# A change to a kernel

A Trainium2 kernel in Tile. Each change is traced through the code before it is run; then its result is given, and at the end why.

## The inputs

From the reference program:

~~~python
D_MODEL = 2048
BATCH = 1
SEQ = 256
DEPTH = 1
N_MEM = 256
EPS = 1e-5
D_MIX = D_MODEL
D_A = D_MIX // 2
D_B = D_MIX - D_A
CHUNK = 128
A_GROUPS = 8
A_GROUP_DIM = D_A // A_GROUPS
HEAD_DIM = 64
B_Q_HEADS = D_B // HEAD_DIM
B_KV_HEADS = 2
B_GROUP = B_Q_HEADS // B_KV_HEADS
WINDOW = 128
BLOCK = 128
X_HEADS = 4
X_HEAD_DIM = D_MODEL // X_HEADS
D_FF = 5632
IN_COLS = 2 * D_A + D_B + 2 * B_KV_HEADS * HEAD_DIM
NEG = -1e30
kernel_name = "hybrid_sgu_swa_sink_macaron_layer"
_drawn_inputs = setup_inputs
def setup_inputs(seed: int = 0) -> dict:
    key = jax.random.key(seed)
    ks = jax.random.split(key, 32)
    L, D, F = DEPTH, D_MODEL, D_FF
    def nrm(k, shape, scale):
        return jax.random.normal(k, shape, dtype=jnp.float32) * scale
    def gain(k, shape):
        return 1.0 + 0.05 * jax.random.normal(k, shape, dtype=jnp.float32)
    return {
        "x": nrm(ks[0], (BATCH, SEQ, D), 1.0),
        "mem": nrm(ks[1], (BATCH, N_MEM, D), 1.0),
        "g_ffn1": gain(ks[2], (L, D)),
        "w1_gate": nrm(ks[3], (L, D, F), D ** -0.5),
        "w1_up": nrm(ks[4], (L, D, F), D ** -0.5),
        "w1_down": nrm(ks[5], (L, F, D), F ** -0.5),
        "g_mix": gain(ks[6], (L, D)),
        "w_in": nrm(ks[7], (L, D, IN_COLS), D ** -0.5),
        "g_v": gain(ks[8], (L, D_A)),
        "w_s": nrm(ks[9], (L, A_GROUPS, CHUNK, CHUNK), 0.5 * CHUNK ** -0.5),
        "b_s": 1.0 + 0.1 * jax.random.normal(ks[10], (L, A_GROUPS, CHUNK), dtype=jnp.float32),
        "sinks": nrm(ks[11], (L, B_Q_HEADS), 0.5),
        "g_a_out": gain(ks[12], (L, D_A)),
        "g_b_out": gain(ks[13], (L, D_B)),
        "w_out": nrm(ks[14], (L, D_MIX, D), D_MIX ** -0.5),
        "g_x": gain(ks[15], (L, D)),
        "g_mem": gain(ks[16], (L, D)),
        "w_xq": nrm(ks[17], (L, D, D), D ** -0.5),
        "w_xkv": nrm(ks[18], (L, D, 2 * D), D ** -0.5),
        "w_xo": nrm(ks[19], (L, D, D), D ** -0.5),
        "g_ffn2": gain(ks[20], (L, D)),
        "w2_gate": nrm(ks[21], (L, D, F), D ** -0.5),
        "w2_up": nrm(ks[22], (L, D, F), D ** -0.5),
        "w2_down": nrm(ks[23], (L, F, D), F ** -0.5),
        "g_final": gain(ks[24], (D,)),
    }
def setup_inputs(seed=0):
    import zlib
    import numpy as np
    out = dict(_drawn_inputs(seed))
    spreads = {}
    factors = {'g_v': 7.448, 'sinks': 4.316, 'g_x': 8.0, 'g_mem': 8.0, 'g_ffn2': 3.952}
    for name, (base, spread) in spreads.items():
        noise = np.random.default_rng([zlib.crc32(name.encode()), seed]).standard_normal(out[name].shape)
        drawn = base * np.exp(spread * noise) if base else spread * noise
        out[name] = __import__('jax').numpy.asarray(drawn.astype(out[name].dtype))
    for name, factor in factors.items():
        out[name] = (out[name] * factor).astype(out[name].dtype)
    return out
~~~

## The kernel

This version passes the check below. Parts that the changes do not touch are left out, as marked.

~~~python
from contextlib import ExitStack
import concourse.bass as bass
import concourse.tile as tile
from concourse import mybir
from concourse.masks import make_identity
from concourse._compat import with_exitstack
F32 = mybir.dt.float32
F32R = mybir.dt.float32r
AF = mybir.ActivationFunctionType
ALU = mybir.AluOpType
AX = mybir.AxisListType
P = 128
T = 256
TB = 2
D = 2048
DA = 1024
# ... lines 17 to 19 left out
NG = D // 512
G_FFN1, G_MIX, G_X, G_MEM, G_FFN2, G_Y, B_S = 0, 16, 32, 48, 64, 80, 96
N_SMALL = 104
@with_exitstack
def layer_kernel(
# ... lines 25 to 29 left out
    memT: bass.AP,
    small: bass.AP,
    rows: bass.AP,
    sinks: bass.AP,
    wsT: bass.AP,
    w1_gu: bass.AP,
    w1_down: bass.AP,
    w_in: bass.AP,
    w_in_kv: bass.AP,
    w_out: bass.AP,
    w_xq: bass.AP,
    w_xkv: bass.AP,
    w_xo: bass.AP,
    w2_gu: bass.AP,
    w2_down: bass.AP,
# ... lines 45 to 50 stand in the diff
    mid = ctx.enter_context(tc.tile_pool(name="mid", bufs=12))
    tmp = ctx.enter_context(tc.tile_pool(name="tmp", bufs=7))
    tiny = ctx.enter_context(tc.tile_pool(name="tiny", bufs=4))
    acc = ctx.enter_context(tc.tile_pool(name="acc", bufs=4, space=bass.MemoryType.PSUM))
    trp = ctx.enter_context(tc.tile_pool(name="trp", bufs=4, space=bass.MemoryType.PSUM))
    uid = [0]
    def nm(s):
        uid[0] += 1
        return f"{s}_{uid[0]}"
    def m4(s):
        return mid.tile([P, 1024], F32, tag="m4", name=nm(s))
    def s2(s):
        return tmp.tile([P, 512], F32, tag="s2", name=nm(s))
    def bank(s):
        return trp.tile([P, 512], F32, tag="tr", name=nm(s))
    warm = const.tile([P, P], F32, name="warm")
    nc.vector.memset(warm, 0.0)
    nc.scalar.copy(tiny.tile([P, 1], F32, tag="warmed", name="warmed"), warm[:, :1])
# ... lines 69 to 71 left out
    ident = const.tile([P, P], F32, name="ident")
    make_identity(nc, ident)
    sm = const.tile([P, N_SMALL], F32, name="sm")
# ... lines 75 to 81 left out
    nc.gpsimd.affine_select(
        out=band[:, :P], in_=band[:, :P], compare_op=ALU.is_gt, fill=NEG,
        base=0, pattern=[[1, P]], channel_multiplier=-1,
    )
    nc.gpsimd.affine_select(
        out=band[:, P:], in_=band[:, P:], compare_op=ALU.is_ge, fill=NEG,
        base=0, pattern=[[-1, P]], channel_multiplier=1,
    )
    h = const.tile([P, TB, D], F32, name="h")
    def rstd_of(parts, n, width, nt=TB):
        ss = tiny.tile([P, nt], F32, tag="ss", name=nm("ss"))
        if n > 1:
            nc.vector.tensor_reduce(out=ss, in_=parts, axis=AX.X, op=ALU.add)
        else:
            ss = parts.rearrange("p t n -> p (t n)")
        ms = tiny.tile([P, nt], F32, tag="ms", name=nm("ms"))
        nc.vector.tensor_scalar(ms, ss, 1.0 / width, EPS, op0=ALU.mult, op1=ALU.add)
        rs = tiny.tile([P, nt], F32, tag="rs", name=nm("rs"), bufs=8)
        nc.gpsimd.tensor_tensor(rs, ms, mhalf[:, :nt], ALU.pow)
        return rs
    def square_into(parts_ap, src, width):
        junk = s2("junk")
        nc.scalar.activation(junk[:, :width], src, AF.Square, accum_out=parts_ap)
    def split_scaled(hi, lo, src, g):
        nc.scalar.activation(hi, src, AF.Copy, scale=g)
# ... lines 107 to 109 left out
    def split(hi, lo, src):
        nc.scalar.copy(hi, src)
        nc.vector.tensor_tensor(lo, src, hi.bitcast(F32), ALU.subtract)
# ... lines 113 to 124 left out
    class Pair:
        def __init__(self, s, kind, base=None):
            self.kind = kind
            self.base = base or form(s)
            if kind == "S":
                self.sums = form(s)
            elif kind == "C":
                if not shared:
                    shared.append(form(s))
                    self.sums = [t[:, :2, :] for t in shared[0]]
                else:
                    self.sums = [t[:, 2:, :] for t in shared.pop()]
        def __getitem__(self, name):
            names, part = BASE[self.kind], self.base
            if name not in names:
                names, part = SUMS[self.kind], self.sums
            i = names.index(name)
            return part[0][:, i, :], part[1][:, i, :]
    def fill(s, p, raw):
        f = s2(s + "f").rearrange("p (k t) -> p k t", k=4)
        n = 1 if p.kind == "S" else 0
        if p.kind == "C":
            f = f[:, :2, :]
            nc.vector.tensor_tensor(f, raw[:, 0:2, :], raw[:, 2:4, :], ALU.subtract)
        elif p.kind == "S":
            nc.vector.tensor_tensor(
                f[:, 0:2, :], raw[:, 0:1, :].to_broadcast([P, 2, P]), raw[:, 1:3, :], ALU.subtract
            )
        split(p.base[0][:, n:, :], p.base[1][:, n:, :], raw[:, n:, :])
        if p.kind == "S":
            nc.vector.tensor_tensor(f[:, 2, :], raw[:, 1, :], f[:, 1, :], ALU.subtract)
            nc.vector.tensor_tensor(f[:, 3, :], raw[:, 3, :], f[:, 2, :], ALU.subtract)
        if p.kind != "N":
            split(p.sums[0], p.sums[1], f)
    def laid(kind, k, tb):
        return BASE[kind].index(f"A{tb + 1}{k + 1}")
    def transposed(s, kind, src):
        ps = bank(s).rearrange("p (k t) -> p k t", k=4)
        for k in range(2):
            for tb in range(TB):
                nc.tensor.transpose(ps[:, laid(kind, k, tb), :], src(tb, k), ident)
        return ps
    def row_tile(kind, v, k):
        return v[:, k::2, :] if kind == "C" else v[:, 2 * k:2 * k + 2, :]
    def pair_from_rows(s, kind, src, gcol):
        ps = transposed(s, kind, src)
        p = Pair(s, kind)
        if kind != "N":
            raw = s2(s + "r").rearrange("p (k t) -> p k t", k=4)
        for k in range(2):
            g = sm[:, gcol + k:gcol + k + 1]
            if kind == "N":
                hi, lo = [row_tile("N", t, k) for t in p.base]
                split_scaled(hi, lo, row_tile("N", ps, k), g)
            else:
                nc.scalar.activation(row_tile(kind, raw, k), row_tile(kind, ps, k), AF.Copy, scale=g)
        if kind != "N":
            fill(s, p, raw)
        return p
    def pair_from_dram(s, srcT, i, gcol, base=None):
        raw = s2(s + "r").rearrange("p (k t) -> p k t", k=2)
        nc.sync.dma_start(raw, srcT[i * T:(i + 1) * T, :].rearrange("(k p) t -> p k t", p=P))
        p = Pair(s, "N", base)
        for k in range(2):
            c = gcol + 2 * i + k
            hi, lo = [row_tile("N", t, k) for t in p.base]
            split_scaled(hi, lo, raw[:, k, :].rearrange("p (b t) -> p b t", b=2), sm[:, c:c + 1])
        return p
# ... lines 193 to 216 left out
    def load(s, w, kind, pieces):
        raw = stream.tile([P, 4, 512], F32, tag="raw", name=nm(s + "w"), bufs=3)
        wh = stream.tile([P, 4, 512], F32R, tag="wh", name=nm(s + "wh"))
# ... lines 220 to 235 left out
        elif pieces:
            for i in pieces:
                nc.sync.dma_start(raw[:, i, :], w[:, i, :])
                split(wh[:, i, :], wl[:, i, :], raw[:, i, :])
        else:
            nc.sync.dma_start(raw, w)
            split(wh, wl, raw)
        return b
    class Unit:
        def __init__(self, s, kinds, late=("P1", "Q6", "Q7", "R")):
            self.s = s
            self.late = late if "S" in kinds else ()
            self.kinds = kinds
            self.left = {}
            for kind in kinds:
                for name, *terms in PRODUCTS[kind]:
                    self.left[name] = self.left.get(name, 0) + 3 * len(terms)
            self.begun = set()
# ... lines 254 to 293 stand in the diff
        ps = [acc.tile([P, 512], F32, tag="acc", name=nm(s)) for _ in range(TB)]
        for c in range(2):
            raw = stream.tile([P, 8, 256], F32, tag="raw", name=nm(s + "w"), bufs=3)
            wh = stream.tile([P, 8, 256], F32R, tag="wh", name=nm(s + "wh"))
            wl = stream.tile([P, 8, 256], F32R, tag="wl", name=nm(s + "wl"))
# ... lines 299 to 305 stand in the diff
                        nc.tensor.matmul(
                            ps[tb][:, :256], x, y[:, k, :],
                            start=c + k + i == 0, stop=c == 1 and k == 7 and i == 2,
                        )
        return ps
    KINDS = "CCSCSCSC"
    KINDS_O = "NSNSNSNN"
    KINDS_X = "NNNNSNSN"
    KINDS_D = "NNNNSNNN" + "NSNSNSN" + "NSNNNNN"
    def adds(s, c, j0, on_block=None):
        def hb(tb, j):
            return h[:, tb, (j0 + j) * 512:(j0 + j + 1) * 512]
        def add(into, src, tb, j, op=ALU.add):
            nc.vector.scalar_tensor_tensor(
                out=into, in0=src, scalar=c, in1=hb(tb, j), op0=ALU.mult, op1=op
            )
        def early(u):
# ... lines 323 to 332 left out
            def rest():
                nc.vector.tensor_tensor(hb(0, 0), hb(0, 0), p1, ALU.add)
                nc.vector.tensor_tensor(hb(0, 1), hb(0, 1), v, ALU.add)
                nc.vector.tensor_tensor(hb(1, 1), hb(1, 1), z, ALU.add)
                nc.vector.tensor_tensor(hb(1, 0), hb(1, 0), z, ALU.subtract)
            if on_block is None:
                later.append((2, rest))
            else:
                later.append((0, rest))
        def late(u):
            for name, tb, j in BLOCKS:
                add(hb(tb, j), u[name], tb, j)
                if on_block is not None:
                    on_block(j0 + j, tb)
        return early, late
    def added_unit(s, w, cb, pairs, on_block, kinds=KINDS_O, late=("P1", "Q6", "Q7", "R")):
        u = Unit(s, kinds, late)
        early, end = adds(s, 1.0, 2 * cb, on_block)
# ... lines 351 to 357 stand in the diff
        acts = [None] * 22
# ... lines 359 to 371 stand in the diff
                nc.vector.tensor_tensor(sg[1], up, sg[1], ALU.mult)
            else:
                nc.vector.scalar_tensor_tensor(
                    out=sg[1], in0=up, scalar=r[:, tb:tb + 1], in1=sg[1], op0=ALU.mult, op1=ALU.mult
# ... lines 376 to 383 stand in the diff
                p1, v, z = s2(s + "p1"), s2(s + "v"), s2(s + "z")
                nc.scalar.copy(p1, u["P1"])
                nc.vector.tensor_tensor(v, u["Q6"], p1, ALU.subtract)
                nc.vector.tensor_tensor(z, u["Q7"], v, ALU.add)
                got.update(p1=p1, v=v, z=z)
            def late(u):
                r = rs()
                p1, v, z = got["p1"], got["v"], got["z"]
                c22 = s2(s + "u")
                nc.vector.tensor_tensor(p1, u["P2"], p1, ALU.add)
                nc.vector.tensor_tensor(c22, u["Q5"], z, ALU.add)
                nc.vector.tensor_tensor(v, u["Q5"], v, ALU.add)
                nc.vector.tensor_tensor(v, u["Q3"], v, ALU.add)
# ... lines 397 to 401 left out
            for i in range(8):
                if c == 10 and i > 1:
                    inner(i - 2)
                push(
                    u, i, wgu[i, c], lambda i=i: get(i),
                    lambda i=i: early(u) if i == 6 else late(u) if i == 7 else None,
                )
        def plain_gu_unit():
            pairs_, prep, rs0 = first
            u = Unit(s + "g", "N" * 8)
            def late():
                r = rs0()
                sg = [s2(s + "sg") for _ in range(TB)]
                for tb, (g, up) in enumerate((("P2", "Q3"), ("Q4", "R"))):
                    gated(u[up], (u[g], sg[tb]), r, tb)
                rows_done(0, sg)
# ... lines 418 to 424 stand in the diff
            plain_gu_unit()
        for c in range(0 if first is None else 1, 11):
            gu_unit(c)
        spans = ((0, 8), (8, 15), (15, 22))
        turns = [[i for q in parts for i in range(*spans[q])] for parts in ((0,), (0, 1), (1, 2), (2,))]
        seq = [i for t in turns for i in t]
        at = 0
        for n, idx in enumerate(turns):
            half = n % 2
            kinds = "".join(KINDS_D[i] for i in idx)
            u = Unit(s + "d", kinds)
            early, late = adds(s + "d", 0.5, 2 * half, on_block if n > 1 else None)
            for q, i in enumerate(idx):
# ... lines 438 to 446 left out
    def next_norm(s, gcol, kinds="NNNNNNNN"):
        mixed = "S" in kinds
        parts = tiny.tile([P, TB, NG], F32, tag="parts", name=nm("parts"))
        pairs = [None] * 8
        done = [0] * NG
        st = {}
        def on_block(j, tb):
            square_into(parts[:, tb, j:j + 1], h[:, tb, j * 512:(j + 1) * 512], 512)
            done[j] += 1
            if not mixed:
                if done[j] == TB:
                    make(j, lambda tb, c: h[:, tb, c:c + P])
            elif j < 2:
                if done[0] + done[1] == 2 * TB:
                    st["est"] = rstd_of(parts[:, :, :2], 2, 1024)
                    for i in range(2):
                        scaled(i)
            elif done[j] == TB:
                scaled(j)
        def scaled(j):
            r = m4(s + "s").rearrange("p (b c) -> p b c", b=TB)
            for tb in range(TB):
                nc.scalar.activation(
                    r[:, tb], h[:, tb, j * 512:(j + 1) * 512], AF.Copy, scale=st["est"][:, tb:tb + 1]
# ... lines 471 to 480 stand in the diff
            return st["rs"]
        return pairs, on_block, rs
    def rstd_left(parts, est):
        ss = tiny.tile([P, TB], F32, tag="ss", name=nm("ss"))
        nc.vector.tensor_reduce(out=ss, in_=parts, axis=AX.X, op=ALU.add)
        ms = tiny.tile([P, TB], F32, tag="ms", name=nm("ms"))
        nc.vector.tensor_scalar(ms, ss, 1.0 / D, EPS, op0=ALU.mult, op1=ALU.add)
        nc.vector.tensor_tensor(ms, ms, est, ALU.mult)
        nc.vector.tensor_tensor(ms, ms, est, ALU.mult)
        rs = tiny.tile([P, TB], F32, tag="rs", name=nm("rs"), bufs=8)
        nc.gpsimd.tensor_tensor(rs, ms, mhalf, ALU.pow)
        return rs
    n0 = []
    n1 = [None] * 8
    parts1 = tiny.tile([P, TB, NG], F32, tag="parts", name=nm("parts"))
    rs1 = []
    def prep1(i):
        if i % 2 == 0:
            quad = [
                mid.tile([P, 2, 4, P], F32R, tag="m4", name=nm("n0" + t)) for t in ("h", "l")
            ]
            for q in range(2):
                n0.append(pair_from_dram("n0", xT, i + q, G_FFN1, [t[:, q] for t in quad]))
        if i in (1, 2):
            for j in (2 * i - 2, 2 * i - 1):
                hj = h[:, :, j * 512:(j + 1) * 512]
                nc.sync.dma_start(hj, x[:, j * 512:(j + 1) * 512].rearrange("(b p) d -> p b d", p=P))
                for tb in range(TB):
                    square_into(parts1[:, tb, j:j + 1], hj[:, tb, :], 512)
        if i == 3:
            rs1.append(rstd_of(parts1, NG, D))
        if i >= 4:
            j = i - 4
            r = m4("n1s").rearrange("p (b c) -> p b c", b=TB)
            for tb in range(TB):
# ... lines 516 to 533 stand in the diff
        for tb in range(TB):
# ... lines 535 to 540 stand in the diff
        k2 = s2("kd")[:, :256].rearrange("p (g a d) -> p g a d", g=2, a=2)
        src = pkv[tb][:, :P].rearrange("p (g d) -> p g d", g=2)
        for dup in range(2):
            nc.vector.tensor_scalar_mul(k2[:, :, dup, :], src, rs2[:, tb:tb + 1])
        v2 = const.tile([P, P], F32, name=f"vv{tb}")
# ... lines 546 to 633 stand in the diff
            for q0 in [b + par for par in range(2) for b in range(0, 8, 2 * per)]:
                hs = slice(q0, q0 + 2 * per - 1, 2)
                ps = bank("sc")
                pv = ps.rearrange("p (a s) -> p a s", a=per)
                for a in range(per):
                    hd = half * 8 + q0 + 2 * a
                    r = (hd % 2) * 64
                    nc.tensor.matmul(
                        pv[:, a, :],
                        qT[hd // 8][r:r + 64, (hd // 2) % 4, n * P:(n + 1) * P],
                        kT[r:r + 64, hd // 8, T - span if n else 0:T if n else P],
                        start=True, stop=True,
                    )
                sc = s2("scs")
                sv = sc.rearrange("p (a s) -> p a s", a=per)
                bnd = band[:, 256 - span:].unsqueeze(1).to_broadcast([P, per, span])
                nc.vector.scalar_tensor_tensor(
                    out=sv, in0=pv, scalar=0.125, in1=bnd, op0=ALU.mult, op1=ALU.add
                )
                mx = tiny.tile([P, 4], F32, tag="mx", name=nm("mx"))
                nc.vector.tensor_reduce(out=mx[:, :per], in_=sv, axis=AX.X, op=ALU.max)
                sk = snk[:, half * 8 + q0:half * 8 + q0 + 2 * per - 1:2]
                nc.vector.tensor_tensor(mx[:, :per], mx[:, :per], sk, ALU.max)
                nc.vector.tensor_tensor(esk[:, hs], sk, mx[:, :per], ALU.subtract)
                nmx = tiny.tile([P, 4], F32, tag="nmx", name=nm("nmx"))
                nc.vector.tensor_scalar_mul(nmx[:, :per], mx[:, :per], -1.0)
                for a in range(per):
                    nc.scalar.activation(
# ... lines 662 to 667 stand in the diff
                        at = (a * ns + b) * P
                        nc.tensor.transpose(
                            pt[:, at:at + P], sv[:, a, b * P:(b + 1) * P], ident
# ... lines 671 to 676 stand in the diff
                        nc.tensor.matmul(
                            po[:, (q0 + 2 * a) * 64:(q0 + 2 * a + 1) * 64],
                            pts[:, at:at + P],
                            vv[b][:, half * 64:(half + 1) * 64],
                            start=b == 0, stop=b == ns - 1,
                        )
# ... lines 683 to 694 stand in the diff
        for name, tb, j in BLOCKS:
# ... lines 696 to 713 stand in the diff
        hi, lo = m4r(s), m4r(s)
        split(hi, lo, src)
        return hi, lo
    def rows_scaled(s, ps, rs):
        out_ = [[s2(s) for _ in range(TB)] for _ in range(2)]
# ... lines 719 to 769 stand in the diff
            passes = [(q[:, k, tb * P:(tb + 1) * P], m[:, k, :])
                      for k in range(4) for q, m in ((qh, kh), (qh, kl), (ql, kh))]
            products(pv[:, tb, :], passes)
        mx = tiny.tile([P, TB], F32, tag="xmx", name=nm("xmx"))
        nc.vector.tensor_reduce(out=mx, in_=pv, axis=AX.X, op=ALU.max)
        nc.vector.tensor_scalar_mul(mx, mx, -XS)
        pr = s2("pr").rearrange("p (b m) -> p b m", b=2)
        den = tiny.tile([P, TB], F32, tag="xden", name=nm("xden"))
        for tb in range(TB):
            nc.scalar.activation(
                pr[:, tb, :], pv[:, tb, :], AF.Exp, bias=mx[:, tb:tb + 1], scale=XS,
                accum_out=den[:, tb:tb + 1],
            )
# ... lines 783 to 790 stand in the diff
                    ptv[:, b, tb * P:(tb + 1) * P], pr[:, tb, b * P:(b + 1) * P], ident
                )
        ph, pl = [
            tmp.tile([P, 512], F32R, tag="s2", name=nm("xpTs")).rearrange("p (b t) -> p b t", b=2)
# ... lines 795 to 801 stand in the diff
                dt_ = 2 * half + i
                passes = [(m[:, b, dt_ * P:(dt_ + 1) * P], p[:, b, :])
                          for b in range(2) for m, p in ((vh, ph), (vh, pl), (vl, ph))]
# ... lines 805 to 823 stand in the diff
    for j in range(2):
        g = m4("gf")
        nc.gpsimd.dma_start(g, rows[1:2, j * 1024:(j + 1) * 1024].to_broadcast([P, 1024]))
        gf.append(g)
    partsf = [tiny.tile([P, NG], F32, tag="partsf", name=nm("partsf")) for _ in range(TB)]
    hg = [[None] * NG for _ in range(TB)]
    def on_final(j, tb):
        hb = h[:, tb, j * 512:(j + 1) * 512]
        square_into(partsf[tb][:, j:j + 1], hb, 512)
        hg[tb][j] = s2("hg")
# ... lines 834 to 840 stand in the diff
            o = hg[tb][i]
            if i == 1 or i > tb + 2:
                nc.scalar.activation(o, o, AF.Copy, scale=rsf)
            else:
                nc.vector.tensor_scalar_mul(o, o, rsf)
            nc.sync.dma_start(out[tb * P:(tb + 1) * P, i * 512:(i + 1) * 512], o)
def kernel(**inputs):
    import numpy as np
    import concourse.bacc as bacc
    from concourse.bass_utils import run_bass_kernel_spmd
    a = {k: np.asarray(v) for k, v in inputs.items()}
    def cols(g):
        return g.reshape(-1, P).T
    x = a["x"].reshape(T, D)
    mem = a["mem"].reshape(T, D)
# ... lines 856 to 860 left out
    rows = np.zeros((2, D), a["g_final"].dtype)
    rows[0, :DA] = a["g_v"][0]
    rows[1] = a["g_final"]
# ... lines 864 to 886 left out
    for f in ("w1", "w2"):
        arrays[f + "_gu"] = quads(a[f + "_gate"][0], a[f + "_up"][0])
        arrays[f + "_down"] = halves(a[f + "_down"][0])
        if f == "w1":
            arrays["w_in"] = halves(a["w_in"][0][:, :3 * DA])
            arrays["w_in_kv"] = chunks(a["w_in"][0][:, 3 * DA:], 256)
            for w in ("w_out", "w_xq", "w_xkv", "w_xo"):
                arrays[w] = halves(a[w][0])
    arrays = {f"in_{k}": np.ascontiguousarray(v) for k, v in arrays.items()}
    nc = bacc.Bacc(
        "TRN2", target_bir_lowering=False, num_devices=1, dynamic_dma_scratch_size=2048
    )
    args = [
        nc.dram_tensor(k, v.shape, mybir.dt.from_np(v.dtype), kind="ExternalInput").ap()
# ... lines 901 to 907 stand in the diff
~~~

## The check

Each version is built for the chip and then run in the instruction-level simulator with its race detector on. The run must end, and the outputs must be finite and agree with the reference within bounds. A version can fail by a data race, a semaphore race, a deadlock, NaN or inf, wrong values, a read of memory that it has not written, or a refusal by the build. The simulator fills memory that was never written with NaN and refuses most reads of bytes that still belong to an earlier tile. Tile gives a tile its slot at its first write; tiles of one tag take their slots in the order in which the code first writes them, while other ready work may be reordered; a deadlock over slots is found when the kernel is built.

## Change 1, to the kernel above

~~~diff
--- before.py
+++ after.py
@@ -45,6 +45,7 @@
     out: bass.AP,
 ):
     nc = tc.nc
+    ctx.enter_context(tc.manual_schedule(engines={mybir.EngineType.PE}))
     const = ctx.enter_context(tc.tile_pool(name="const", bufs=1))
     stream = ctx.enter_context(tc.tile_pool(name="stream", bufs=2))
     fp = ctx.enter_context(tc.tile_pool(name="fp", bufs=14))
@@ -254,40 +255,71 @@
             self.banks = {}
         def __getitem__(self, name):
             return self.banks[name]
-        def multiply(self, p, b):
+        def multiply(self, p, b, by_bank):
+            steps, behind = [], []
             for name, *terms in PRODUCTS[p.kind]:
                 if name not in self.banks:
                     pool, tag = (trp, "tr") if name in self.late else (acc, "acc")
                     self.banks[name] = pool.tile([P, 512], F32, tag=tag, name=nm(self.s + name))
                 for an, bn in terms:
                     (ah, al), (bh, bl) = p[an], b[bn]
-                    for x, y in ((ah, bh), (al, bh), (ah, bl)):
-                        self.left[name] -= 1
-                        nc.tensor.matmul(
-                            self.banks[name], x, y,
-                            start=name not in self.begun, stop=self.left[name] == 0,
-                        )
-                        self.begun.add(name)
+                    steps += [(name, ah, bh), (name, al, bh)]
+                    last = steps if by_bank or (p.kind == "S" and bn[0] == "B") else behind
+                    last.append((name, ah, bl))
+            for n, (name, x, y) in enumerate(steps + behind):
+                self.left[name] -= 1
+                nc.tensor.matmul(
+                    self.banks[name], x, y, start=name not in self.begun, stop=self.left[name] == 0
+                )
+                self.begun.add(name)
+                if n % 6 == 5:
+                    side_step()
+    side = []
+    now = [0]
+    held = [False]
+    def side_add(gen):
+        side.append([now[0], gen])
+    def side_run(item):
+        try:
+            item[0] = now[0] + next(item[1])
+        except StopIteration:
+            side.remove(item)
+    def side_step():
+        now[0] += 1
+        if not held[0]:
+            for item in side:
+                if item[0] <= now[0]:
+                    side_run(item)
+                    return
+    def until(done):
+        while not done():
+            side_run(side[0])
+    def have(pairs, i):
+        until(lambda: pairs[i] is not None)
+        return pairs[i]
     pending = []
     later = []
     def flush():
         while pending:
-            u, p, b, post = pending.pop(0)
-            u.multiply(p(), b)
+            u, i, p, b, post = pending.pop(0)
+            if "R" in u.late and "S" in u.kinds:
+                held[0] = u.kinds.index("S") <= i <= u.kinds.rindex("S")
+            u.multiply(p(), b, i in (0, len(u.kinds) - 1))
+            held[0] = False
             if post is not None:
                 post()
     def push(u, i, w, p, post=None, pieces=None):
         b = load(u.s, w, u.kinds[i], pieces)
         flush()
-        pending.append((u, p, b, post))
+        pending.append((u, i, p, b, post))
         for n, f in [x for x in later if x[0] == 0]:
             f()
         later[:] = [(n - 1, f) for n, f in later if n]
     BLOCKS = (("P2", 0, 0), ("Q3", 0, 1), ("R", 1, 1), ("Q4", 1, 0))
     def unit(s, w, cb, pairs):
-        u = Unit(s, "N" * len(pairs))
-        for i, p in enumerate(pairs):
-            push(u, i, w[i, cb], lambda p=p: p)
+        u = Unit(s, "N" * 8)
+        for i in range(8):
+            push(u, i, w[i, cb], lambda i=i: have(pairs, i))
         flush()
         return {(tb, j): u[name] for name, tb, j in BLOCKS}
     def narrow_unit(s, w, pairs):
@@ -299,7 +331,8 @@
             nc.sync.dma_start(raw, w[c, 0])
             split(wh, wl, raw)
             for k in range(8):
-                p = pairs[(c * 8 + k) // 2]
+                p = have(pairs, (c * 8 + k) // 2)
+                side_step()
                 for tb in range(TB):
                     hi, lo = p[f"A{tb + 1}{k % 2 + 1}"]
                     for i, (x, y) in enumerate(((hi, wh), (lo, wh), (hi, wl))):
@@ -351,7 +384,7 @@
         last = len(kinds) - 1
         for i in range(len(kinds)):
             push(
-                u, i, w[i, cb], lambda i=i: pairs[i],
+                u, i, w[i, cb], lambda i=i: have(pairs, i),
                 lambda i=i: early(u) if i == kinds.rindex("S") else end(u) if i == last else None,
             )
     def ffn(s, get, rs, wgu, wd, on_block, first=None):
@@ -359,13 +392,16 @@
         pairs = [None] * 22
         def rows_done(c, rows_):
             a = m4(s + "a").rearrange("p (q k t) -> p q k t", q=2, k=4)
-            for q in range(2):
-                ps = transposed(
-                    s + "a", KINDS_D[2 * c + q],
-                    lambda tb, k: rows_[tb][:, (2 * q + k) * P:(2 * q + k + 1) * P],
-                )
-                nc.scalar.copy(a[:, q], ps)
-                acts[2 * c + q] = a[:, q]
+            def work():
+                for q in range(2):
+                    yield 6 if q == 0 else 1
+                    ps = transposed(
+                        s + "a", KINDS_D[2 * c + q],
+                        lambda tb, k: rows_[tb][:, (2 * q + k) * P:(2 * q + k + 1) * P],
+                    )
+                    nc.scalar.copy(a[:, q], ps)
+                    acts[2 * c + q] = a[:, q]
+            side_add(work())
         def gated(up, sg, r, tb):
             nc.scalar.activation(sg[1], sg[0], AF.Silu, scale=1.0 if r is None else r[:, tb:tb + 1])
             if r is None:
@@ -376,8 +412,9 @@
                 )
         def inner(i):
             if pairs[i] is None:
+                raw = have(acts, i)
                 pairs[i] = Pair(s + "a", KINDS_D[i])
-                fill(s + "a", pairs[i], acts[i])
+                fill(s + "a", pairs[i], raw)
         def gu_unit(c):
             got = {}
             def early(u):
@@ -418,7 +455,7 @@
             for i in range(8):
                 prep(i)
                 push(
-                    u, i, wgu[i, 0], lambda i=i: pairs_[i], late if i == 7 else None,
+                    u, i, wgu[i, 0], lambda i=i: have(pairs_, i), late if i == 7 else None,
                     pieces=(1, 3, 0, 2) if i == 0 else None,
                 )
         if first is not None:
@@ -471,10 +508,13 @@
                 )
             make(j, lambda tb, c: r[:, tb, c - j * 512:c - j * 512 + P])
         def make(j, src):
-            for i in (2 * j, 2 * j + 1):
-                pairs[i] = pair_from_rows(
-                    s, kinds[i], lambda tb, k: src(tb, (2 * i + k) * P), gcol + 2 * i
-                )
+            def work():
+                for i in (2 * j, 2 * j + 1):
+                    yield 4 if i % 2 == 0 and mixed else 1
+                    pairs[i] = pair_from_rows(
+                        s, kinds[i], lambda tb, k: src(tb, (2 * i + k) * P), gcol + 2 * i
+                    )
+            side_add(work())
         def rs():
             if "rs" not in st:
                 st["rs"] = rstd_left(parts, st["est"]) if mixed else rstd_of(parts, NG, D)
@@ -516,18 +556,20 @@
                 nc.scalar.activation(
                     r[:, tb], h[:, tb, j * 512:(j + 1) * 512], AF.Copy, scale=rs1[0][:, tb:tb + 1]
                 )
-            for q in range(2):
-                n1[2 * j + q] = pair_from_rows(
-                    "n1", KINDS[2 * j + q],
-                    lambda tb, k: r[:, tb, (2 * q + k) * P:(2 * q + k + 1) * P],
-                    G_FFN1 + 4 * j + 2 * q,
-                )
+            def work():
+                for q in range(2):
+                    yield 3 if q == 0 else 1
+                    n1[2 * j + q] = pair_from_rows(
+                        "n1", KINDS[2 * j + q],
+                        lambda tb, k: r[:, tb, (2 * q + k) * P:(2 * q + k + 1) * P],
+                        G_FFN1 + 4 * j + 2 * q,
+                    )
+            side_add(work())
     n2, on2, rs2_ = next_norm("n2", G_MIX)
     ffn(
-        "f1", lambda i: n1[i], lambda: None, w1_gu, w1_down, on2,
+        "f1", lambda i: have(n1, i), lambda: None, w1_gu, w1_down, on2,
         first=(n0, prep1, lambda: rs1[0]),
     )
-    rs2 = rs2_()
     mT = []
     partsm = tiny.tile([P, TB, NG], F32, tag="parts", name=nm("parts"))
     def mem_squares(j):
@@ -535,6 +577,30 @@
             mr = s2("mr")
             nc.gpsimd.dma_start(mr, mem[tb * P:(tb + 1) * P, j * 512:(j + 1) * 512])
             square_into(partsm[:, tb, j:j + 1], mr, 512)
+    qs = [m4("qs") for _ in range(TB)]
+    qT = [None] * 2
+    pq = unit("q", w_in, 2, n2)
+    rs2 = rs2_()
+    for name, tb, j in BLOCKS:
+        nc.scalar.activation(
+            qs[tb][:, j * 512:(j + 1) * 512], pq[tb, j], AF.Copy, scale=rs2[:, tb:tb + 1]
+        )
+    def queries():
+        for j in range(2):
+            qt = m4("qT").rearrange("p (c t) -> p c t", c=4)
+            for c in range(0, 4, 2):
+                yield 1
+                pt = bank("qTp")
+                for i in range(2):
+                    for tb in range(TB):
+                        col = (j * 4 + c + i) * P
+                        nc.tensor.transpose(
+                            pt[:, (i * TB + tb) * P:(i * TB + tb + 1) * P],
+                            qs[tb][:, col:col + P], ident,
+                        )
+                nc.scalar.copy(qt[:, c:c + 2, :], pt.rearrange("p (c t) -> p c t", c=2))
+            qT[j] = qt
+    side_add(queries())
     pkv = narrow_unit("kv", w_in_kv, n2)
     kd, vv = [], []
     for tb in range(TB):
@@ -546,88 +612,29 @@
         nc.vector.tensor_scalar_mul(v2, pkv[tb][:, P:256], rs2[:, tb:tb + 1])
         kd.append(k2)
         vv.append(v2)
-    kT = s2("kT").rearrange("p (g t) -> p g t", g=2)
-    pk = bank("kTp")
-    for g in range(2):
-        for tb in range(TB):
-            nc.tensor.transpose(
-                pk[:, (g * TB + tb) * P:(g * TB + tb + 1) * P],
-                kd[tb][:, g, :, :].rearrange("p a d -> p (a d)"), ident,
-            )
-    nc.vector.tensor_copy(kT.rearrange("p g t -> p (g t)"), pk)
-    qs = [m4("qs") for _ in range(TB)]
-    qT = []
-    pq = unit("q", w_in, 2, n2)
-    for name, tb, j in BLOCKS:
-        nc.scalar.activation(
-            qs[tb][:, j * 512:(j + 1) * 512], pq[tb, j], AF.Copy, scale=rs2[:, tb:tb + 1]
-        )
-    for j in range(2):
-        qt = m4("qT").rearrange("p (c t) -> p c t", c=4)
-        for c in range(0, 4, 2):
-            pt = bank("qTp")
-            for i in range(2):
-                for tb in range(TB):
-                    col = (j * 4 + c + i) * P
-                    nc.tensor.transpose(
-                        pt[:, (i * TB + tb) * P:(i * TB + tb + 1) * P],
-                        qs[tb][:, col:col + P], ident,
-                    )
-            nc.scalar.copy(qt[:, c:c + 2, :], pt.rearrange("p (c t) -> p c t", c=2))
-        qT.append(qt)
-        mem_squares(j)
-    wst = m4("wst")
-    nc.gpsimd.dma_start(wst, wsT)
-    wsv = wst.rearrange("p (g t) -> p g t", g=8)
-    nc.gpsimd.affine_select(
-        out=wsv, in_=wsv, compare_op=ALU.is_ge, fill=0.0,
-        base=0, pattern=[[0, 8], [1, P]], channel_multiplier=-1,
-    )
-    gv = m4("gv")
-    nc.gpsimd.dma_start(gv, rows[0:1, :DA].to_broadcast([P, DA]))
-    v = [m4("v") for _ in range(TB)]
-    partsv = tiny.tile([P, TB, 2], F32, tag="partsv", name="partsv")
-    pv_ = unit("v", w_in, 1, n2)
-    for j in range(2):
-        mem_squares(2 + j)
-    for name, tb, j in BLOCKS:
-        vb = v[tb][:, j * 512:(j + 1) * 512]
-        nc.scalar.activation(vb, pv_[tb, j], AF.Gelu, scale=rs2[:, tb:tb + 1])
-        square_into(partsv[:, tb, j:j + 1], vb, 512)
-    rsv = rstd_of(partsv, 2, DA)
-    for tb in range(TB):
-        nc.vector.scalar_tensor_tensor(
-            out=v[tb], in0=v[tb], scalar=rsv[:, tb:tb + 1], in1=gv, op0=ALU.mult, op1=ALU.mult
-        )
-    ya = [m4("u") for _ in range(TB)]
-    partsa = tiny.tile([P, TB, 2], F32, tag="partsa", name="partsa")
-    pu = unit("u", w_in, 0, n2)
-    mT += [pair_from_dram("mT", memT, i, G_MEM) for i in range(8)]
-    for name, tb, j in BLOCKS:
-        ub = ya[tb][:, j * 512:(j + 1) * 512]
-        nc.scalar.activation(ub, pu[tb, j], AF.Gelu, scale=rs2[:, tb:tb + 1])
-        psv = bank("sv")
-        for i in range(4):
-            g = j * 4 + i
-            nc.tensor.matmul(
-                psv[:, i * P:(i + 1) * P], wsv[:, g, :], v[tb][:, g * P:(g + 1) * P],
-                start=True, stop=True,
-            )
-        for i in range(4):
-            g = j * 4 + i
-            blk = ub[:, i * P:(i + 1) * P]
-            nc.vector.scalar_tensor_tensor(
-                out=blk, in0=psv[:, i * P:(i + 1) * P], scalar=sm[:, B_S + g:B_S + g + 1],
-                in1=blk, op0=ALU.add, op1=ALU.mult,
-            )
-        square_into(partsa[:, tb, j:j + 1], ub, 512)
-    rsm = rstd_of(partsm, NG, D)
+    kT = const.tile([P, 2, T], F32, name="kT")
+    def keys():
+        yield 3
+        pk = bank("kTp")
+        for g in range(2):
+            for tb in range(TB):
+                nc.tensor.transpose(
+                    pk[:, (g * TB + tb) * P:(g * TB + tb + 1) * P],
+                    kd[tb][:, g, :, :].rearrange("p a d -> p (a d)"), ident,
+                )
+        nc.vector.tensor_copy(kT.rearrange("p g t -> p (g t)"), pk)
+    side_add(keys())
     yb = [m4("yb") for _ in range(TB)]
-    for n in range(TB):
-        ns = n + 1
-        per = 4 // ns
-        span = P * ns
-        for half in range(2):
+    partsb = tiny.tile([P, TB, 2], F32, tag="partsb", name="partsb")
+    attended = []
+    def attend(lane):
+        yield 6 + 3 * lane
+        until(lambda: qT[1] is not None)
+        for n in range(TB):
+            half = lane
+            ns = n + 1
+            per = 4 // ns
+            span = P * ns
             po = bank("wop")
             den = tiny.tile([P, 8], F32, tag="den", name=nm("den"))
             esk = tiny.tile([P, 8], F32, tag="esk", name=nm("esk"))
@@ -662,6 +669,7 @@
                         sv[:, a, :], sv[:, a, :], AF.Exp, bias=nmx[:, a:a + 1],
                         accum_out=den[:, q0 + 2 * a:q0 + 2 * a + 1],
                     )
+                yield 6
                 pt = bank("pT")
                 for a in range(per):
                     for b in range(ns):
@@ -671,6 +679,7 @@
                         )
                 pts = s2("pTs")
                 nc.vector.tensor_copy(pts, pt)
+                yield 3
                 for a in range(per):
                     for b in range(ns):
                         at = (a * ns + b) * P
@@ -683,12 +692,88 @@
             nc.scalar.activation(esk, esk, AF.Exp)
             nc.vector.tensor_tensor(den, den, esk, ALU.add)
             nc.vector.reciprocal(den, den)
+            ybh = yb[n][:, half * 512:(half + 1) * 512]
             nc.vector.tensor_tensor(
-                yb[n][:, half * 512:(half + 1) * 512].rearrange("p (a d) -> p a d", a=8),
+                ybh.rearrange("p (a d) -> p a d", a=8),
                 po.rearrange("p (a d) -> p a d", a=8),
                 den.unsqueeze(2).to_broadcast([P, 8, 64]),
                 ALU.mult,
             )
+            square_into(partsb[:, n, half:half + 1], ybh, 512)
+            attended.append(n)
+    for lane in range(2):
+        side_add(attend(lane))
+    wst = m4("wst")
+    nc.gpsimd.dma_start(wst, wsT)
+    wsv = wst.rearrange("p (g t) -> p g t", g=8)
+    nc.gpsimd.affine_select(
+        out=wsv, in_=wsv, compare_op=ALU.is_ge, fill=0.0,
+        base=0, pattern=[[0, 8], [1, P]], channel_multiplier=-1,
+    )
+    gv = m4("gv")
+    nc.gpsimd.dma_start(gv, rows[0:1, :DA].to_broadcast([P, DA]))
+    v = [m4("v") for _ in range(TB)]
+    partsv = tiny.tile([P, TB, 2], F32, tag="partsv", name="partsv")
+    pv_ = unit("v", w_in, 1, n2)
+    for j in range(2):
+        mem_squares(j)
+    for name, tb, j in BLOCKS:
+        vb = v[tb][:, j * 512:(j + 1) * 512]
+        nc.scalar.activation(vb, pv_[tb, j], AF.Gelu, scale=rs2[:, tb:tb + 1])
+        square_into(partsv[:, tb, j:j + 1], vb, 512)
+    rsv = rstd_of(partsv, 2, DA)
+    for tb in range(TB):
+        nc.vector.scalar_tensor_tensor(
+            out=v[tb], in0=v[tb], scalar=rsv[:, tb:tb + 1], in1=gv, op0=ALU.mult, op1=ALU.mult
+        )
+    ya = [m4("u") for _ in range(TB)]
+    partsa = tiny.tile([P, TB, 2], F32, tag="partsa", name="partsa")
+    ny = [None] * 8
+    pu = unit("u", w_in, 0, n2)
+    for j in range(2, 4):
+        mem_squares(j)
+    rsm = rstd_of(partsm, NG, D)
+    mT += [pair_from_dram("mT", memT, i, G_MEM) for i in range(8)]
+    for name, tb, j in BLOCKS:
+        nc.scalar.activation(
+            ya[tb][:, j * 512:(j + 1) * 512], pu[tb, j], AF.Gelu, scale=rs2[:, tb:tb + 1]
+        )
+    def y_pairs(s, rows_, parts, gcol, k0):
+        rs = rstd_of(parts, 2, DA)
+        for tb in range(TB):
+            nc.vector.tensor_scalar_mul(rows_[tb], rows_[tb], rs[:, tb:tb + 1])
+        for i in range(4):
+            yield 3 if i == 0 else 1
+            ny[k0 + i] = pair_from_rows(
+                s, KINDS_O[k0 + i],
+                lambda tb, k: rows_[tb][:, (2 * i + k) * P:(2 * i + k + 1) * P],
+                gcol + 2 * i,
+            )
+    def gate():
+        for name, tb, j in BLOCKS:
+            yield 1
+            psv = bank("sv")
+            ub = ya[tb][:, j * 512:(j + 1) * 512]
+            for i in range(4):
+                g = j * 4 + i
+                nc.tensor.matmul(
+                    psv[:, i * P:(i + 1) * P], wsv[:, g, :], v[tb][:, g * P:(g + 1) * P],
+                    start=True, stop=True,
+                )
+            for i in range(4):
+                g = j * 4 + i
+                blk = ub[:, i * P:(i + 1) * P]
+                nc.vector.scalar_tensor_tensor(
+                    out=blk, in0=psv[:, i * P:(i + 1) * P], scalar=sm[:, B_S + g:B_S + g + 1],
+                    in1=blk, op0=ALU.add, op1=ALU.mult,
+                )
+            square_into(partsa[:, tb, j:j + 1], ub, 512)
+        yield 4
+        yield from y_pairs("ya", ya, partsa, G_Y, 0)
+        while len(attended) < 2 * TB:
+            yield 2
+        yield from y_pairs("yb", yb, partsb, G_Y + 8, 4)
+    side_add(gate())
     mv = [m4("mv") for _ in range(4)]
     for cb in range(2):
         pv_ = unit("mv", w_xkv, 2 + cb, mT)
@@ -696,18 +781,6 @@
             nc.scalar.activation(
                 mv[2 * cb + j][:, tb * 512:(tb + 1) * 512], pv_[tb, j], AF.Copy, scale=rsm[:, tb:tb + 1]
             )
-    def scaled_pairs(s, rows_, parts, gcol, k0):
-        rs = rstd_of(parts, 2, DA)
-        for tb in range(TB):
-            nc.vector.tensor_scalar_mul(rows_[tb], rows_[tb], rs[:, tb:tb + 1])
-        return [
-            pair_from_rows(
-                s, KINDS_O[k0 + i],
-                lambda tb, k: rows_[tb][:, (2 * i + k) * P:(2 * i + k + 1) * P],
-                gcol + 2 * i,
-            )
-            for i in range(4)
-        ]
     def m4r(s):
         return mid.tile([P, 1024], F32R, tag="m4", name=nm(s))
     def split4(s, src):
@@ -719,51 +792,43 @@
         for name, tb, j in BLOCKS:
             nc.scalar.activation(out_[j][tb], ps[tb, j], AF.Copy, scale=rs[:, tb:tb + 1])
         return out_
-    def transposed4(s, rows_):
-        flat = m4(s)
+    mk = [None] * 4
+    def memory_keys(hd, rows_):
+        flat = m4("mkT")
         dst = flat.rearrange("p (k t) -> p k t", k=4)
         for half in range(2):
-            ps = bank(s)
-            pv = ps.rearrange("p (k t) -> p k t", k=2)
+            yield 2
+            pv = bank("mkTp").rearrange("p (k t) -> p k t", k=2)
             for i in range(2):
                 for tb in range(TB):
                     c = (2 * half + i) * P
                     nc.tensor.transpose(pv[:, i, tb * P:(tb + 1) * P], rows_[tb][:, c:c + P], ident)
             nc.vector.tensor_copy(dst[:, 2 * half:2 * half + 2, :], pv)
-        return flat
-    ny = scaled_pairs("ya", ya, partsa, G_Y, 0)
-    mk = []
+        mk[hd] = flat
     for cb in range(2):
         kr = rows_scaled("mk", unit("mk", w_xkv, cb, mT), rsm)
         for j in range(2):
-            mk.append(transposed4("mkT", kr[j]))
-    partsb = tiny.tile([P, TB, 2], F32, tag="partsb", name="partsb")
-    for tb in range(TB):
-        for j in range(2):
-            square_into(partsb[:, tb, j:j + 1], yb[tb][:, j * 512:(j + 1) * 512], 512)
-    ny += scaled_pairs("yb", yb, partsb, G_Y + 8, 4)
+            side_add(memory_keys(2 * cb + j, kr[j]))
     n3, on3, rs3_ = next_norm("n3", G_X)
+    until(lambda: ny[7] is not None)
     for cb in range(2):
         added_unit("wo", w_out, cb, ny, on3)
     flush()
-    rs3 = rs3_()
     XS = float(512 ** -0.5)
-    xo = []
-    qr = {}
-    for hd in range(4):
-        if hd % 2 == 0:
-            both = rows_scaled("xq", unit("xq", w_xq, hd // 2, n3), rs3)
-            qr[hd], qr[hd + 1] = both
-        qh, ql = [m4r("xqT") for _ in range(2)]
-        qh, ql = [t.rearrange("p (k t) -> p k t", k=4) for t in (qh, ql)]
+    xo = [None] * 8
+    def attend_memory(hd, rows_):
+        qh, ql = [m4r("xqT").rearrange("p (k t) -> p k t", k=4) for _ in range(2)]
         for half in range(2):
+            yield 2 if half == 0 else 1
             pv = bank("xqTp").rearrange("p (k t) -> p k t", k=2)
             for i in range(2):
                 for tb in range(TB):
                     c = (2 * half + i) * P
-                    nc.tensor.transpose(pv[:, i, tb * P:(tb + 1) * P], qr[hd][tb][:, c:c + P], ident)
+                    nc.tensor.transpose(pv[:, i, tb * P:(tb + 1) * P], rows_[tb][:, c:c + P], ident)
             split(qh[:, 2 * half:2 * half + 2, :], ql[:, 2 * half:2 * half + 2, :], pv)
+        until(lambda: mk[hd] is not None)
         kh, kl = [t.rearrange("p (k m) -> p k m", k=4) for t in split4("mkh", mk[hd])]
+        yield 2
         ps = bank("xs")
         pv = ps.rearrange("p (b m) -> p b m", b=2)
         for tb in range(TB):
@@ -783,8 +848,9 @@
         nc.vector.reciprocal(den, den)
         for tb in range(TB):
             nc.vector.tensor_scalar_mul(pr[:, tb, :], pr[:, tb, :], den[:, tb:tb + 1])
-        pt = bank("xpT")
-        ptv = pt.rearrange("p (b t) -> p b t", b=2)
+        vh, vl = [t.rearrange("p (b c) -> p b c", b=2) for t in split4("mvh", mv[hd])]
+        yield 6
+        ptv = bank("xpT").rearrange("p (b t) -> p b t", b=2)
         for b in range(2):
             for tb in range(TB):
                 nc.tensor.transpose(
@@ -795,7 +861,7 @@
             for _ in range(2)
         ]
         split(ph, pl, ptv)
-        vh, vl = [t.rearrange("p (b c) -> p b c", b=2) for t in split4("mvh", mv[hd])]
+        yield 3
         for half in range(2):
             pv = bank("xo").rearrange("p (k t) -> p k t", k=2)
             for i in range(2):
@@ -805,19 +871,27 @@
                 products(pv[:, i, :], passes)
             i = 2 * hd + half
             kind = KINDS_X[i]
-            xo.append(Pair("xo", kind))
+            p = Pair("xo", kind)
             if kind == "N":
-                split(xo[i].base[0].rearrange("p k t -> p (k t)"),
-                      xo[i].base[1].rearrange("p k t -> p (k t)"),
+                split(p.base[0].rearrange("p k t -> p (k t)"),
+                      p.base[1].rearrange("p k t -> p (k t)"),
                       pv.rearrange("p k t -> p (k t)"))
-                continue
-            raw = s2("xor").rearrange("p (k t) -> p k t", k=4)
-            for k in range(2):
-                for tb in range(TB):
-                    nc.scalar.copy(raw[:, laid(kind, k, tb), :], pv[:, k, tb * P:(tb + 1) * P])
-            fill("xo", xo[i], raw)
+            else:
+                raw = s2("xor").rearrange("p (k t) -> p k t", k=4)
+                for k in range(2):
+                    for tb in range(TB):
+                        nc.scalar.copy(raw[:, laid(kind, k, tb), :], pv[:, k, tb * P:(tb + 1) * P])
+                fill("xo", p, raw)
+            xo[i] = p
+            yield 1
+    for cb in range(2):
+        both = rows_scaled("xq", unit("xq", w_xq, cb, n3), rs3_())
+        for j in range(2):
+            side_add(attend_memory(2 * cb + j, both[j]))
     n4, on4, rs4_ = next_norm("n4", G_FFN2, KINDS)
     for cb in range(2):
+        if cb == 1:
+            until(lambda: xo[7] is not None)
         added_unit("xo", w_xo, cb, xo, on4, KINDS_X, ("P1", "Q5", "Q6", "Q7"))
     flush()
     gf = []
@@ -834,7 +908,7 @@
         nc.vector.tensor_tensor(
             hg[tb][j], hb, gf[j // 2][:, (j % 2) * 512:(j % 2 + 1) * 512], ALU.mult
         )
-    ffn("f2", lambda i: n4[i], rs4_, w2_gu, w2_down, on_final)
+    ffn("f2", lambda i: have(n4, i), rs4_, w2_gu, w2_down, on_final)
     for tb in range(TB):
         rsf = rstd_of(partsf[tb].rearrange("p (t n) -> p t n", t=1), NG, D, 1)
         for i in range(NG):
@@ -901,7 +975,7 @@
         for k, v in arrays.items()
     ]
     args.append(nc.dram_tensor("out", (T, D), F32, kind="ExternalOutput").ap())
-    with tile.TileContext(nc, schedule_with_timeline_sim=True) as tc:
+    with tile.TileContext(nc) as tc:
         layer_kernel(tc, *args)
     r = run_bass_kernel_spmd(nc, [arrays], core_ids=[0])
     return r.results[0]["out"].reshape(1, T, D)
~~~

### Trace

1. The diff, hunk by hunk.
- Entry: `tc.manual_schedule(engines={mybir.EngineType.PE})`, so TensorE keeps program order.
- `multiply` gains `by_bank`; lo products may be deferred to `behind`; `side_step()` runs every sixth matmul. New names `side`, `now`, `held`, `until`, `have`. `pending` becomes a 5-tuple.
- `unit`, `narrow_unit`, `added_unit` and `plain_gu_unit` fetch pairs through `have`.
- `rows_done`, `make`, `prep1`: transposes ("tr" banks) move into generators.
- The q unit moves before kv; `qT` and `keys` become side work; `kT` moves from tag s2 to `const`.
- Attention becomes two lanes, `gate` holds the sv matmuls and y pairs, and `memory_keys` and `attend_memory` are generators.
- `rs2_()` is called after the q unit; the last hunk drops `schedule_with_timeline_sim=True`.

2. Accumulation flags. `left[name]` is still decremented once per matmul, three per term, and `begun` is added after the first. Deferral changes order inside one call only. `start` is true at the first matmul issued in that bank and `stop` at the count zero. Each name owns a whole 512-column bank, so no side matmul shares it; the Trainium skill's PSUM page limits a `first_mm` clear to that 2 KiB bank and the quadrants written. Closed by `start=name not in self.begun`.

3. Re-entrancy. `side_step` runs inside `multiply`; can a generator run while already executing? `attend` calls `until(lambda: qT[1] is not None)`, which runs `side[0]`. If `side[0]` were the running `attend`, `next` would raise "generator already executing". `queries` is added before both lanes. Lane 0 reaches `until` only after `yield 6`; if `queries` is unfinished it still precedes lane 0 in `side`, so `side[0]` is `queries` or something older. If it has finished, `qT[1]` is set and the loop does not run. The same holds for `memory_keys` against `attend_memory`: all four key items are added earlier. Closed by list order.

4. `side_run` removal. `item[0] = now[0] + next(item[1])`; StopIteration leads to `side.remove(item)`, which compares lists by equality. Two items match only with the same number and the same generator object, so it removes the right one. In `side_step`, `return` follows the run, so the changed list is not iterated further. An inner `until` under a running item removes other items only. Closed.

5. Starvation in `until`. `while not done(): side_run(side[0])`. `side[0]` may be `gate`, which spins on `while len(attended) < 2 * TB: yield 2`. `gate` is added after both lanes, so it is `side[0]` only when both lanes have ended and `attended` has 4 entries. Lanes append once per n: 2 × 2 = 4 = 2·TB. No endless loop at build. An empty `side` would raise IndexError: `have(acts, i)` needs `rows_done(c)` already added.

6. Acts order. In `gu_unit(10)`, `inner(i - 2)` runs for i=2..7, that is acts 0..5, from `rows_done` of c 0..2, added by posts long before. In the down part, acts 20 and 21 come from `late` of c=10, which is the post of the last gu push. That post runs in `flush()` of the next push. The down turns begin with span (0, 8), so 20 and 21 are needed only in later turns. The lines 438 to 446 are left out, but the printed order suits. The 22-act buffers `a` are m4 tiles, 11 of 12 slots; this needs a slot check.

7. m4 slots during f1. `rows_done` allocates `a` eagerly by `m4(...)`, but first write is in `work`. The slot comes at first write, by PSUM→SBUF copy order. In the first FFN, n0 quads occupy 8 m4 tiles (i=0,2,4,6, two each), and `m4("n1s")` adds four at i=4..7: 12 in total. `a` for c=0 is written at the earliest six steps after unit 0's late post, when the n1 sides are older in the list. n1s tiles are read only by the transposes in `work`. Does an `a` write wait on a slot whose release lies behind it on PE? Slot 13 takes the slot of the first n0 quad, whose last matmul is in unit 0 at i=1, already issued. Later `a` tiles take the slots of the n0 quads and of the n1s tiles, the latter read by sides done by unit 1. Closed by `n1[2*j+q]` being needed in gu_unit(1).

8. m4 order mixes n1s with n0. Order of first write is h0,l0 (i=0), h,l (i=2), h,l + n1s0 (i=4), n1s1, h,l + n1s2 (i=6), n1s3: 12 tiles, no waiting. Lambdas: `r` in `prep1` and `i` in the generator are per call; `j` also. In `rows_done`, lambda `q` is consumed at once within `transposed`. In `make`, `src` from `scaled` closes over that call's `r` and `j`. Late binding is harmless.

9. `fp` slots, bufs=14: does a pair's first write wait on a reader behind it in PE order? PE is now fixed, so a cycle would be real. The forms' shape and tag are in left-out lines 113 to 124. For N pairs each is hi and lo. n1 pairs of kinds "CCSCSCSC" count per pair: C uses base 2 plus half of a shared 2 → 3; S uses 4. "C C S C S C S C" gives 5×3+3×4=27 halves, a shared leftover included. If `fp` held these in one tag, the old code would already be beyond 14, so pool layout is not determinable here; the forms depend on hidden lines. What changes is time order: ny, n2 and mT pairs.

10. Live pairs in the middle. n2 (8 pairs) is used by q, kv, v and u. mT (8 pairs, from `pair_from_dram` with default base, so `form`) is created after `unit("u")`, whose final `flush()` has issued the last n2 matmul. Before, the same placement. ny is built by `gate` during mv/mk units while mT is live. Before, `ny = scaled_pairs("ya", ...)` stood between the mv and mk units, with mT live too: 8 N pairs plus 4. Now `y_pairs("yb")` may also be built before the mk units end, so 8 mT plus 8 ny are live at once: mT 8×2 = 16 halves, ny "NSNSNSNN" = 5×2+3×4 = 22 halves, 38 in all. Before, yb pairs were formed after the last mk unit, when mT slots were free by then.

11. Does that exceed the pool? If all forms share one tag of `fp` with 14 buffers and a buffer of [P,4,P] held hi or lo, even 8 N pairs of mT (16 halves) plus n2 would not fit; the passing code holds mT complete for mv and mk, and n1 27 halves. A `form` thus cannot be one-tag 14 halves unless each buffer holds a hi/lo couple: then mT takes 8, ya pairs N,S,N,S take 1+2+1+2 = 6, and the shared leftover of n1 takes 1, total 15, so one couple waits for an mT slot. n1: C 5×1 base plus 3 shared (5 C make 3), S 3×2 = 6, total 14, exactly `bufs=14`. So the count is couples and the limit is 14.

12. With that count, yb pairs "NSNN" add 5 couples: 8 + 6 + 1 + 5 = 20 > 14. When does the fifth ny (index 4) get written? Its first write waits for an mT slot. mT pair 0's last reader is the mk cb=1 unit, i=0. If `gate` emits ny[4] before that on the program, does PE wait in a cycle? `split_scaled` reads a "tr" bank written by the transpose, then releases it; its ScalarE write into ny[4] would wait for mT[1]'s slot, so ScalarE queue order matters: later loads' `split(wh, ...)` are ScalarE `copy` instructions, but ScalarE is not in `manual_schedule`, so other ready work is reordered. The remaining cause would be PE itself: later transposes needing "tr" banks (4), held by the waiting pair, before mk matmuls.

13. Timing of `gate` by the step counter. An N pair has eight products' worth of terms over 4 banks: 4 blocks × 2 terms × 3 = 24 matmuls, so 4 steps; a unit of 8 pairs is 32 steps. After u: mv units give 64 steps, mk 64 more. Attention lanes are added after kv: v (32 steps) and u (32 steps), 64 before `gate`. Each lane: n=0 has per=4, q0 loop over b in range(0,8,8), par 2: 2 trips; n=1 has per=2, b in 0,4: 4 trips. Six trips × (6+3) = 54 plus 6 or 9, contention small: both end near step 64 to 75. `gate` then: four yields of 1, 4, then ya 3+1+1+1, about 12 to 15 steps; yb 3+1+1+1, done by about 25 steps, inside mv cb=0. So ny[4] to ny[7] are emitted in the mv units, well before the mk units.

14. ny[4] needs transposes into a "tr" bank, then its base couple, the 16th live. "S"-in-kinds does not matter for mv: unit kinds are N, `late=()`, all banks in acc, so mv matmuls do not need "tr". Yet ny[4..7] take four "tr" banks with `transposed`. For N kinds `split_scaled` reads `ps` directly while writing the base: the bank is held until the slot arrives. ny[4] is N (KINDS_O[4] = "N"), ny[5] "S", ny[6] and ny[7] "N". ny[5] first copies to raw, freeing its bank. So ny[4], ny[6], ny[7] hold three banks, the fourth remains free. raw of ny[5] and `f` take s2 slots.

15. Next "tr" users on PE: `memory_keys`, added after mk cb=0 (step about 96 after gate) with `yield 2`, two banks per head, released by a VectorE copy. One bank is free, and they pass one by one. `mkT` flats need m4 slots: live m4 are mv 4, qs/qT finished, wst, gv, v released, ya released after ny[3]; `yb` 2 held by ny[4..7] transposes already issued. Fine. Then mk cb=1 matmuls issue; the last use of mT[0] comes at cb=1, i=0; ny[3]'s sums get its slot, and ny[4] gets that of mT[1].

16. s2 pressure, bufs=7. Held while ny[5] waits: its raw `ybr` and its `f` (s2 as well). `f` is allocated by the subtract and S sums; with the `f` of ny[3], whose sums wait too, three s2 slots are stuck. `rows_scaled("mk")` needs four s2 tiles for the cb=0 drain: 3+4 = 7 ≤ 7, and cb=1's four more reuse those released by the memory_keys transposes, with PE order issuing those during cb=1. Same-tag order stands. So no cycle from s2 at that count, while couples' own tag order allows ny[3] sums, then ny[4], ny[5] base, ny[5] sums, ny[6], ny[7]: these need mT[0] to mT[5], all released in mk cb=1. n3 pairs follow much later, after `until(ny[7])`.

17. Are ya's 6 couples free with n2's? n2 takes 8 plus mT 8 plus the shared leftover 1 = 17: mT[5], mT[6], mT[7] wait for n2[0], n2[1], n2[2], last used in u, issued before. Lookups close. `kv` uses `rs2`, now computed after q; it is defined before. `pair_from_dram` raws are s2, read by ScalarE and VectorE only.

18. Attention s2: `scs` and `pTs` per lane, up to 2+2, plus `junk`. With lane interleave, sv waits 6 steps and is held across `mr`, which ends without PE. 7 slots suffice. "tr" banks: `po` per lane 2, held for n; leaves 2 for sc/pT/psv. `sc` is drained at once, pT drained by copy. `gate`'s psv and pair banks drain too: while a lane is late, the yb pairs wait for `attended`. No overflow.

19. "tr" banks in mixed units. Wo: `late` is four names P1,Q6,Q7,R, all four "tr" banks. A side item needing a bank while all four late banks are open is blocked by PE order; `held[0]` covers i from first to last S, and R, used in N pairs, lives until the unit's last i. P1, Q6, Q7 close at rindex("S") and drain in `early`. Afterwards three banks remain. Before index("S") the only late bank begun is R. But `have` inside a held range calls `until`: it is evaluated as `p()` in the arguments after `held[0]` is set, and `until` ignores `held`. For wo all ny exist by `until(ny[7])`; for xo cb=1, xo[7] is awaited; xo cb=0 uses late ("P1","Q5","Q6","Q7") without "R", so `held` stays false.

20. xo cb=0 needs a count. KINDS_X is "NNNNSNSN"; the four late names are S-only or shared; at i=4 the S pair opens P1,Q5,Q6,Q7 in all four "tr" banks, until i=6. For i=5 and 6, `have(xo, i)` must not need side work that takes "tr" banks. `p()` for i=5 runs when pending item 5 is flushed, with the banks open on PE. xo[5] belongs to hd=2 half 1, xo[6] and xo[7] to hd=3. The four attend items are added: hd 0,1 after xq cb=0; hd 2,3 after xq cb=1, just before this unit. Each takes 2+1+2+6+3+1 = about 15 steps. Units i=0..3 give 4 steps each, 16 steps; hd 0,1 ran during xq cb=1. hd 2 and 3 start at unit start, yields in parallel, one run per step: each has 7 resumptions, 14 runs in 16 steps. `have(xo, 4)` at i=4 forces `side[0]`=hd 2 to half 0's end. Then the S multiply starts at i=4 with `held` False, and `side_step` after six matmuls may run hd 3 or hd 2's half 1: `bank("xo")` as a fifth "tr" tile while P1,Q5,Q6,Q7 are open.

21. The fifth tile waits for P1's bank, released after `early` reads it, which follows S at i=6 on PE. The matmuls of `bank("xo")` are ahead of i=6 in fixed PE order. That is a cycle for an "xo" tile that PE first writes while all four are open, before `early`. By step 16: hd 2 resumes at about 2,3,5,11,14,15; hd 3 at about 3,4,6,12,15,16, ready times shifted by collisions. Its half 1 then lands at step 16 or 17. The xo unit's push also delays nothing: i=0..3 consume exactly 16 `side_step` calls, while push of cb=0 i=0 flushes the pending xq? `unit` ends in `flush()`, so no extra steps. Counting hd 2 from 0: 2 (transpose, half 0), 3 (half 1), 5 (xs), 11 (xpT), 14 (xo half 0), 15 (half 1). hd 3, also ready at 2, loses: 4? step 3 goes to hd 2, as it is first in list, so 4, 6 after step 5 goes to hd 2, 8, 14 taken by hd 2, 15 taken, so 16 (xpT)... resumption order: half 0 at 4, half 1 at 5→taken, 6, xs at 8, xpT at 14→taken, 15→taken, 16, then +3 = 19 for xo half 0, 20 half 1. Step 17 onward is inside the S pair of i=4.

22. Correction check of step 21: the first yield. Items enter with `now[0]` and are unstarted; the first step runs them up to `yield 2`. hd 2 starts at 1, hd 3 at 2, so everything is later still, hd 3's xo banks at about 20 to 22. An S pair has seven products' worth of steps, so i=4 spans at least steps 17 to 22, unless bank opening order leaves one free: PRODUCTS is not printed, but an S pair feeds all four late names by its end, and i=5, i=6 add more steps before `early`. Either there, or at `have(xo, 6)` for i=6 which forces hd 3, the "xo" tile falls between the opening and `early` at `kinds.rindex("S")` = 6. `xo[6]` itself is needed by i=6, the S pair that closes P1: that pair can only be computed via `bank("xo")`.

23. Would the old code meet the same? It finished all xo before the unit. In the change only `if cb == 1: until(xo[7])` guards, not cb=0. Can xo[6] be computed before i=4? Only if hd 3's `bank("xo")` is issued by step 16, against step 20 or later. Could other names in acc reduce "tr" use? `late` names P1,Q5,Q6,Q7 go to `trp`, 4 of 4; acc takes P2,Q3,Q4,R. However self.late opens them in S pairs only if N products name none of them; N uses BLOCKS names P2,Q3,R,Q4, consistent.

24. Weighing. Accumulation flags, generator order and middle couples close; the pools' exact layout is unseen. The xo cb=0 unit opens four "tr" banks at i=4 while hd 3's "xo" banks are still to be issued, with TensorE in program order and the closing product depending on them. One doubt remains: whether older side items drain earlier, for example steps while xq runs do not apply to hd 2/3, added after. The forecast is a slot deadlock, found at build.

Verdict before the run: it deadlocks (chance of passing: 30 in 100).

### Result

The version deadlocked.

~~~text
DeadlockException: Deadlock detected!
Tile xowh_1660_9679 (needed by I-9682, InstTensorCopy from kernel.py::112) is waiting for a slot of tag 'wh' of pool 'stream' (bufs=2); all of that tag's slots are held by xowh_1634_9554, xowh_1644_9594.
Tile xow_1684_9805 (needed by I-9808, InstDMACopy from kernel.py::242) is waiting for a slot of tag 'raw' of pool 'stream' (bufs=3); all of that tag's slots are held by xow_1659_9678, xow_1665_9717, xow_1677_9771.
Tile xo_1649_9619 (needed by I-9620, InstMatmult from kernel.py::116) is waiting for a slot of tag 'tr' of pool 'trp' (bufs=4); all of that tag's slots are held by xoP1_1636_9559, xoQ5_1637_9560, xoQ6_1639_9562, xoQ7_1638_9561.
If the tiles on a line above must be live at the same time, raise bufs= for their tag or give some of them another tag.
  line 978, in kernel: with tile.TileContext(nc) as tc:
~~~

## Trying a fix

Steps 20 to 23 found it: xo_1649_9619 is the fifth "tr" tile, ahead of the closing products for xoP1_1636, xoQ5_1637, xoQ6_1639 and xoQ7_1638. The 'wh' and 'raw' lines follow from that. Every memory bank must precede the first S pair; earlier N pairs may overlap.

~~~diff
--- before.py
+++ after.py
@@ -383,7 +383,11 @@
         early, end = adds(s, 1.0, 2 * cb, on_block)
         last = len(kinds) - 1
+        def ready(i):
+            if i == kinds.index("S"):
+                have(pairs, last)
+            return have(pairs, i)
         for i in range(len(kinds)):
             push(
-                u, i, w[i, cb], lambda i=i: have(pairs, i),
+                u, i, w[i, cb], lambda i=i: ready(i),
                 lambda i=i: early(u) if i == kinds.rindex("S") else end(u) if i == last else None,
             )
~~~

`flush` calls `ready(4)` before `multiply` opens P1, Q5, Q6 and Q7, so heads 2 and 3 emit all their "tr" tiles first; the N pairs still overlap them. For wo every pair already exists. The main risk is a second fault hidden behind this one: the n4 side work must finish before the S pairs of xo cb=1, which likely holds by 24 matmuls per N or C pair. The s2 and m4 slots are tight too. Chance of passing: 76 in 100.

The patched version passed the check.

The run confirms that forcing all pairs at the first S pair removes the deadlock; the patched version was not run on a chip. The patch cures the fault for the check. "Every memory bank must precede" is too strong: `xo[7]` is read only at i=7, after `early`, so its bank could wait if side steps were held. That overlap is given up. `held[0]` still ignores this `late` tuple. The forecast's 24 matmuls rest on the unprinted `PRODUCTS`.

## Why change 1 failed

The deciding rule comes from the message and the pool's `bufs=4`: with TensorE in program order, a tile that TensorE first writes may not wait for a slot that only matmuls behind that write can free. Before the change one loop built all of `xo`, with every bank it needed, before the first `added_unit("xo", ...)`. Afterwards `held[0]` stays False here, and `until(lambda: xo[7] is not None)` guards only `cb == 1`.

On a chip. The build stops while the instructions are being ordered, so no program exists and nothing reaches a chip.

The trace in hindsight. The forecast was right. Step 20 decided it, with steps 21 and 22.

Step 22 says an S pair's "seven products' worth of steps" spans "17 to 22"; seven products of three matmuls are 21, and one step per six gives three, 17 to 19. Step 21's times "0", "4", "16" start too early, as step 22 notes. Replayed with 24 matmuls per N pair, hd 2 sets `xo[4]` at step 15 and `xo[5]` at step 16, so `have(xo, 4)` forces nothing, against step 20. That step's "7 resumptions, 14 runs in 16 steps" is also wrong: seven yields take eight resumptions, and in this replay 11 runs fall in the first 16 steps. Step 17 goes to ending hd 2; hd 3 reaches `bank("xpT")` at step 18 and `bank("xo")` about 21, inside i=5. The names agree: `xo_1649` was made after `xowh_1644`, likely the i=6 weights, while `xowh_1634`, likely the i=5 weights, was still held. That it is hd 3's is likely.

Step 9's 27 halves do not include the shared leftover as it says: five C pairs make three shared forms, which gives 28, the 14 couples of step 11. Steps 9 to 12 and 14 to 17 rest in part on the unprinted form layout and guessed couples; the message names no `fp` tile. The product table is also unprinted. The patched version passed the whole check, so no second fault of the build stood behind this one.

To carry over. When transposes or small products become side work between matmuls in a fixed TensorE order, check for every unit that no side item can ask for a bank of a pool while that unit's open sums hold all its slots, and that every operand that needs such a bank and is read before those sums close takes its bank before they fill the pool.
